# A change to a kernel

A Trainium2 kernel in Tile. Each change is traced through the code before it is run; then its result is given, and at the end why.

## The inputs

From the reference program:

~~~python
D_MODEL = 1024
BATCH = 1
SEQ = 512
DEPTH = 2
N_HEADS = 8
N_KV_HEADS = 2
HEAD_DIM = 64
GQA_GROUP = N_HEADS // N_KV_HEADS
ATTN_WIDTH = N_HEADS * HEAD_DIM
KV_WIDTH = N_KV_HEADS * HEAD_DIM
WINDOW = 128
BLOCK = 128
ROPE_THETA = 500000.0
ROT_DIM = HEAD_DIM // 4
POOL_SIZES = (2, 4, 8, 16)
POOL_WIDTH = D_MODEL // 2
POOL_GROUP = POOL_WIDTH // len(POOL_SIZES)
N_BRANCHES = 2
IN_WIDTH = ATTN_WIDTH + 2 * KV_WIDTH + POOL_WIDTH + N_BRANCHES * D_MODEL
D_FF = 2816
EPS = 1e-6
kernel_name = "hybrid_swa_pool_macaron_encoder"
_drawn_inputs = setup_inputs
def setup_inputs(seed: int = 0) -> dict:
    key = jax.random.key(seed)
    ks = jax.random.split(key, 22)
    L = DEPTH
    return {
        "x": jax.random.normal(ks[0], (BATCH, SEQ, D_MODEL), jnp.float32),
        "ffn1_norm": _gain(ks[1], (L, D_MODEL)),
        "ffn1_w1": _w(ks[2], (L, D_MODEL, D_FF), D_MODEL),
        "ffn1_w3": _w(ks[3], (L, D_MODEL, D_FF), D_MODEL),
        "ffn1_w2": _w(ks[4], (L, D_FF, D_MODEL), D_FF),
        "mix_norm": _gain(ks[5], (L, D_MODEL)),
        "w_in": _w(ks[6], (L, D_MODEL, IN_WIDTH), D_MODEL),
        "b_gate": 0.02 * jax.random.normal(ks[7], (L, N_BRANCHES * D_MODEL), jnp.float32),
        "attn_sink": 0.5 * jax.random.normal(ks[8], (L, N_HEADS), jnp.float32),
        "pool_w": _w(ks[9], (L, len(POOL_SIZES), POOL_GROUP, POOL_GROUP), POOL_GROUP),
        "pool_scale": _gain(ks[10], (L, POOL_WIDTH)),
        "w_branch_attn": _w(ks[11], (L, ATTN_WIDTH, D_MODEL), ATTN_WIDTH),
        "w_branch_pool": _w(ks[12], (L, POOL_WIDTH, D_MODEL), POOL_WIDTH),
        "w_out": _w(ks[13], (L, D_MODEL, D_MODEL), D_MODEL),
        "ffn2_norm": _gain(ks[14], (L, D_MODEL)),
        "ffn2_w1": _w(ks[15], (L, D_MODEL, D_FF), D_MODEL),
        "ffn2_w3": _w(ks[16], (L, D_MODEL, D_FF), D_MODEL),
        "ffn2_w2": _w(ks[17], (L, D_FF, D_MODEL), D_FF),
        "final_norm": _gain(ks[18], (D_MODEL,)),
    }
def setup_inputs(seed=0):
    import zlib
    import numpy as np
    out = dict(_drawn_inputs(seed))
    spreads = {}
    factors = {'b_gate': 8.0, 'attn_sink': 25.66}
    for name, (base, spread) in spreads.items():
        noise = np.random.default_rng([zlib.crc32(name.encode()), seed]).standard_normal(out[name].shape)
        drawn = base * np.exp(spread * noise) if base else spread * noise
        out[name] = __import__('jax').numpy.asarray(drawn.astype(out[name].dtype))
    for name, factor in factors.items():
        out[name] = (out[name] * factor).astype(out[name].dtype)
    return out
~~~

## The kernel

This version passes the check below. Lines that stand in the diff are not repeated here, as marked.

~~~python
from contextlib import ExitStack
import numpy as np
import concourse.bass as bass
import concourse.tile as tile
from concourse import mybir
from concourse._compat import with_exitstack
F32 = mybir.dt.float32
F32R = mybir.dt.float32r
AF = mybir.ActivationFunctionType
ALU = mybir.AluOpType
AX = mybir.AxisListType
PSUM = bass.MemoryType.PSUM
P = 128
D = 1024
S = 512
DEPTH = 2
KD = D // P
NT = S // P
H = 8
HD = 64
KVH = 2
GRP = H // KVH
AW = H * HD
KVW = KVH * HD
PW = D // 2
PG = 4
POOLS = (2, 4, 8, 16)
DFF = 2816
KF = DFF // P
ROT = HD // 4
HALF = ROT // 2
WINDOW = 128
# ... lines 33 to 42 stand in the diff
_COLS = {}
def _layout():
    _COLS["g1", 0] = (0, KD)
    _COLS["ident"] = (KD, P)
    at = KD + P
    for l in range(DEPTH):
        for name, n in (("g1", KD), ("gm", KD), ("g2", KD), ("bg", 2 * KD), ("ps", PG), ("sk", H)):
            if (name, l) not in _COLS:
                _COLS[name, l] = (at, n)
                at += n
    for name, n in (("cos", NT * HALF), ("sin", NT * HALF), ("ic", PG * 2 * HALF), ("mask", 3 * P)):
        _COLS[name] = (at, n)
        at += n
    return at
NCOLS = _layout()
@with_exitstack
def encoder_kernel(ctx, tc, x, vec, gfin, w1a, w3a, w2a, w_in, pool_w, w_ba, w_bp, w_out, w1b, w3b, w2b, out):
# ... lines 60 to 66 stand in the diff
    pp = ctx.enter_context(tc.tile_pool(name="pp", bufs=8, space=PSUM))
    counter = [0]
    def uniq(s):
        counter[0] += 1
# ... lines 71 to 78 stand in the diff
        return ap.bitcast(F32)
    vt = cst.tile([P, NCOLS], F32, name="vt")
    first = KD + P
    nc.scalar.dma_start(out=vt[:, :first], in_=vec[:, :first])
    ones = cst.tile([P, P], F32R, name="ones")
    nc.vector.memset(f(ones), 1.0)
    warm = sm.tile([P, 1], F32, tag="warm", name="warm", bufs=1)
    nc.scalar.activation(warm, f(ones)[:, :1], AF.Sigmoid)
    identr = cst.tile([P, P], F32R, name="identr")
    def col(key, i=0, n=1):
        at = _COLS[key][0] + i
        return vt[:, at : at + n]
    ident = col("ident", 0, P)
    blank = tmp(F32R)
    nc.gpsimd.memset(f(blank), 0.0)
    idle = bank()
    for _ in range(WARM):
        nc.tensor.matmul(idle, lhsT=ones, rhs=blank, start=True, stop=True)
    nsk = cst.tile([P, DEPTH * H], F32, name="nsk")
    def tables():
        nc.scalar.dma_start(out=vt[:, first:], in_=vec[:, first:])
# ... lines 100 to 145 stand in the diff
    def ksteps(k0, k1, step=KC):
        return [(k, min(step, k1 - k)) for k in range(k0, k1, step)]
# ... lines 148 to 156 stand in the diff
                        piece(wsrc(w3, k, n, 0, 256))
# ... lines 158 to 170 stand in the diff
    C_KV, C_P, C_GA, C_GB = AW, AW + 2 * KVW, AW + 2 * KVW + PW, AW + 2 * KVW + PW + D
    for l in range(DEPTH):
        plan_ffn(w1a[l], w3a[l], w2a[l], l == 0, False)
        wi = w_in[l]
        for k, n in ksteps(0, KD, 2):
            piece(wsrc(wi, k, n, 0, 512))
        plan_pair(wi, C_KV)
        for c in range(2):
            plan_pair(wi, C_P + 256 * c)
        for c in range(4):
            plan_pair(wi, C_GA + 256 * c)
            if c == 3:
                piece([(0, P, (PG, P), pool_w[l].rearrange("g c d -> c g d"))])
        for c in range(4):
            if c == 0:
                for e in range(ATT_GB):
                    plan_pair(wi, C_GB + 256 * e)
            if c >= ATT_GB:
                plan_pair(wi, C_GB + 256 * c)
            piece(wsrc(w_bp[l], 0, 4, 256 * c, 256))
            rows = w_ba[l].rearrange("(g r d) c -> g d r c", g=KVH, r=GRP)
            piece([(g * HD, (g + 1) * HD, (GRP, 256), rows[g][:, :, 256 * c : 256 * (c + 1)]) for g in range(KVH)])
        for c in range(4):
            plan_pair(w_out[l], 256 * c)
        plan_ffn(w1b[l], w3b[l], w2b[l], False, l == DEPTH - 1)
    def mm3(ps, lh, ll, rh, rl, start, stop):
        nc.tensor.matmul(ps, lhsT=lh, rhs=rh, start=start, stop=False)
        nc.tensor.matmul(ps, lhsT=lh, rhs=rl, start=False, stop=False)
        nc.tensor.matmul(ps, lhsT=ll, rhs=rh, start=False, stop=stop)
    def pair(us, k0=0, k1=KD, between=None):
        ps = [bank(), bank()]
        for k, n in ksteps(k0, k1):
            wh, wl = weights()
            for j in range(n):
                if between is not None:
                    between()
                uh, ul = us[k + j - k0]
                for t in range(2):
                    c = slice(t * P, (t + 1) * P)
                    first, last = k + j == k0, k + j == k1 - 1
                    mm3(ps[t], wh[:, j, c], wl[:, j, c], uh, ul, first, last)
        return ps
# ... lines 213 to 225 stand in the diff
    class Norm:
        def __init__(self):
            self.acc = None
        def add(self, src, eng=None):
            if self.acc is None:
                self.acc = sm.tile([P, 512], F32, tag="acc", name=uniq("acc"), bufs=1)
                nc.scalar.activation(self.acc, src, AF.Square)
            else:
                sq = tmp()
                nc.scalar.activation(sq, src, AF.Square)
                (eng or nc.vector).tensor_tensor(out=self.acc, in0=self.acc, in1=sq, op=ALU.add)
        def split(self):
            self.h, self.l = tmp(F32R), tmp(F32R)
            split_sb(self.acc, self.h, self.l)
        def root(self, r, total, n):
            v, s, t = tmp()[:, :n], tmp()[:, :n], tmp()[:, :n]
            nc.vector.tensor_scalar(v, total, 1.0 / D, EPS, ALU.mult, ALU.add)
            nc.scalar.activation(s, v, AF.Sqrt)
            nc.vector.reciprocal(out=r, in_=s)
            nc.vector.tensor_tensor(out=t, in0=r, in1=r, op=ALU.mult)
            nc.vector.tensor_tensor(out=t, in0=t, in1=v, op=ALU.mult)
            nc.vector.tensor_scalar(t, t, -0.5, 1.5, ALU.mult, ALU.add)
            nc.vector.tensor_tensor(out=r, in0=r, in1=t, op=ALU.mult)
        def rows(self):
            ps = bank()
            nc.tensor.matmul(ps, lhsT=ones, rhs=self.h, start=True, stop=False)
            nc.tensor.matmul(ps, lhsT=ones, rhs=self.l, start=False, stop=True)
            r = sm.tile([P, 512], F32, tag="rrow", name=uniq("rrow"), bufs=1)
            self.root(r, ps, 512)
            return r
        def cols(self):
            ps = bank()
            for t in range(NT):
                c = slice(t * P, (t + 1) * P)
                nc.tensor.matmul(ps[:, 2 * t : 2 * t + 2], lhsT=self.h[:, c], rhs=ones[:, :2], start=True, stop=False)
                nc.tensor.matmul(ps[:, 2 * t : 2 * t + 2], lhsT=self.l[:, c], rhs=ones[:, :2], start=False, stop=True)
            r = sm.tile([P, NT], F32, tag="rcol", name=uniq("rcol"), bufs=2)
            self.root(r, ps[:, : 2 * NT].rearrange("p (t e) -> p t e", e=2)[:, :, 0], NT)
            return r
    xs = []
    for k in range(KD):
# ... lines 267 to 275 stand in the diff
        for k, n in ksteps(0, KD, 2):
# ... lines 277 to 283 stand in the diff
                uh, ul = us[k + j]
                for b in range(2):
                    for t in range(2):
                        c = slice(t * P, (t + 1) * P)
                        mm3(ps[b][t], w[b][0][:, j, c], w[b][1][:, j, c], uh, ul, k + j == 0, k + j == KD - 1)
        return us, norm, ps
    def residual(k, ps, scale, gain):
        if scale == 1.0:
            nc.vector.tensor_tensor(out=xs[k], in0=ps, in1=xs[k], op=ALU.add)
        else:
            nc.vector.scalar_tensor_tensor(out=xs[k], in0=ps, scalar=scale, in1=xs[k], op0=ALU.mult, op1=ALU.add)
        if gain is not None:
            u = gained(xs[k], col(gain, k))
# ... lines 297 to 303 stand in the diff
            ta = []
            for t in range(2):
                a = tmp()
                nc.vector.tensor_tensor(out=a, in0=p[t], in1=r, op=ALU.mult)
                s = tmp()
                nc.scalar.activation(s, a, AF.Sigmoid)
                nc.vector.tensor_tensor(out=a, in0=a, in1=s, op=ALU.mult)
                nc.vector.tensor_tensor(out=a, in0=a, in1=r, op=ALU.mult)
                ta.append(a)
            return ta
        def gated(p, ta, gs):
# ... lines 315 to 347 stand in the diff
        for e in range(2):
# ... lines 349 to 361 stand in the diff
        ps = [[bank() for _ in range(NT)] for _ in range(2)]
        for e in range(2):
            for k, n in ksteps(f0, f1 - KC, 2):
                wh, wl = weights()
                for j in range(n):
                    gh, gl = gs[k + j - f0]
                    for t in range(NT):
                        c = slice(t * P, (t + 1) * P)
                        mm3(ps[e][t], gh[:, c], gl[:, c], wh[:, j, :], wl[:, j, :], k + j == f0, False)
        tail = []
        for e in range(2):
            tail.append([w for _ in ksteps(f1 - KC, f1, 2) for w in weights()])
        for t in range(NT):
            c = slice(t * P, (t + 1) * P)
            ss = sm.tile([P, 2], F32, tag="ss", name=uniq("ss"))
            for e in range(2):
                for k in range(KC):
                    gh, gl = gs[f1 - KC + k - f0]
                    mm3(ps[e][t], gh[:, c], gl[:, c], *tail[e][k], False, k == KC - 1)
                v = xn[t][e]
                nc.vector.scalar_tensor_tensor(out=v, in0=ps[e][t], scalar=0.5, in1=v, op0=ALU.mult, op1=ALU.add)
                sq = tmp()
                nc.scalar.activation(sq, v, AF.Square, accum_out=ss[:, e : e + 1])
                nc.vector.tensor_tensor(out=v, in0=v, in1=gf[e], op=ALU.mult)
            tot, r = (sm.tile([P, 1], F32, tag=n, name=uniq(n)) for n in ("tot", "rf"))
            nc.vector.tensor_tensor(out=tot, in0=ss[:, 0:1], in1=ss[:, 1:2], op=ALU.add)
            Norm().root(r, tot, 1)
            nc.vector.tensor_scalar(xn[t][0], xn[t][0], r, None, ALU.mult)
            nc.sync.dma_start(out=out[c, :512], in_=xn[t][0])
            nc.scalar.activation(xn[t][1], xn[t][1], AF.Copy, scale=r)
            nc.scalar.dma_start(out=out[c, 512:], in_=xn[t][1])
    def mixer(l, us, norm, gain):
        norm.split()
        pq = [bank() for _ in range(NT)]
        for k, n in ksteps(0, KD, 2):
            wh, wl = weights()
            for j in range(n):
                uh, ul = us[k + j]
                for t in range(NT):
                    c = slice(t * P, (t + 1) * P)
                    first, last = k + j == 0, k + j == KD - 1
                    mm3(pq[t], uh[:, c], ul[:, c], wh[:, j, :], wl[:, j, :], first, last)
# ... lines 404 to 410 stand in the diff
            t1, t2 = view[:, :, :HALF], view[:, :, HALF:ROT]
            m = [sm.tile([P, 8, HALF], F32, tag="rope", name=uniq("rope"), bufs=8)[:, :n, :] for _ in range(4)]
            for o, a, b in ((m[0], t1, c), (m[1], t2, s), (m[2], t2, c), (m[3], t1, s)):
                nc.vector.tensor_tensor(out=o, in0=a, in1=b, op=ALU.mult)
            nc.vector.tensor_tensor(out=t1, in0=m[0], in1=m[1], op=ALU.subtract)
            nc.vector.tensor_tensor(out=t2, in0=m[2], in1=m[3], op=ALU.add)
        qs = [[], []]
        for t in range(NT):
# ... lines 419 to 425 stand in the diff
                nc.vector.tensor_tensor(out=v[:, :, 1, :], in0=src, in1=f(v[:, :, 0, :]), op=ALU.subtract)
                qs[g].append(q)
        pk = [bank() for _ in range(NT)]
        for k, n in ksteps(0, KD):
            wh, wl = weights()
            for j in range(n):
                uh, ul = us[k + j]
                for t in range(NT):
# ... lines 434 to 441 stand in the diff
            for g in range(KVH):
                src = pk[t][:, P + g * HD : P + (g + 1) * HD]
                hi, lo = (vs[g][:, t * P + e * HD : t * P + (e + 1) * HD] for e in (g, 1 - g))
                nc.scalar.activation(hi, src, AF.Copy, scale=rc[:, t : t + 1])
                nc.vector.scalar_tensor_tensor(
                    out=lo, in0=src, scalar=rc[:, t : t + 1], in1=f(hi), op0=ALU.mult, op1=ALU.subtract
                )
        ks = []
        for t in range(NT):
# ... lines 451 to 457 stand in the diff
            for u in range(2):
                nc.vector.tensor_tensor(out=v[:, :, 1, u, :], in0=kv, in1=f(v[:, :, 0, u, :]), op=ALU.subtract)
            ks.append(q)
        pls, wins = [], []
        def finish(n):
            for _ in range(n):
                g = len(pls)
                w = POOLS[g]
                s, a = wins.pop(0)
                o = tmp()
                nc.vector.scalar_tensor_tensor(
                    out=o, in0=s[:, PAD : PAD + S], scalar=1.0 / w, in1=a[:, PAD : PAD + S], op0=ALU.mult, op1=ALU.subtract
                )
                e = w // 2
                for side, at in ((0, 0), (1, S - e)):
                    ic = col("ic", (g * 2 + side) * HALF, e)
                    z = sm.tile([P, HALF], F32, tag="edge", name=uniq("edge"), bufs=4)[:, :e]
                    nc.vector.tensor_tensor(out=z, in0=s[:, PAD + at : PAD + at + e], in1=ic, op=ALU.mult)
                    nc.vector.tensor_tensor(out=o[:, at : at + e], in0=z, in1=a[:, PAD + at : PAD + at + e], op=ALU.subtract)
                pls.append(split_sb(o))
        for c in range(2):
            ps = pair(us)
            if c == 0:
                r = norm.rows()
            for t in range(2):
                g = 2 * c + t
                w = POOLS[g]
                n = S + 2 * PAD
                a = tmp(n=n)
                nc.gpsimd.memset(a[:, :PAD], 0.0)
                nc.gpsimd.memset(a[:, PAD + S :], 0.0)
                nc.vector.tensor_tensor(out=a[:, PAD : PAD + S], in0=ps[t], in1=r, op=ALU.mult)
                s = a
                lo, hi = 1, n
                b = tmp(n=n)
                nc.gpsimd.tensor_tensor(out=b[:, lo:hi], in0=a[:, lo - 1 : hi - 1], in1=a[:, lo:hi], op=ALU.add)
                s = b
                m = 1
                while 2 * m < w:
                    lo, hi = lo + m, hi - m
                    b = tmp(n=n)
                    nc.gpsimd.tensor_tensor(out=b[:, lo:hi], in0=s[:, lo - m : hi - m], in1=s[:, lo + m : hi + m], op=ALU.add)
                    s, m = b, 2 * m
                wins.append((s, a))
            if c == 0:
                finish(2)
        kt = [[None, None], [None, None]]
        qt = [None] * H
        def turn_k(g, e):
            ps = bank()
# ... lines 508 to 532 stand in the diff
            q = qt[h][:, i * P : (i + 1) * P]
            keys = slice(j0 * P, j1 * P)
            nc.tensor.matmul(ps[:, :n], lhsT=q, rhs=kt[g][0][:, keys], start=True, stop=False)
# ... lines 536 to 542 stand in the diff
                scalar=LEAST,
                op0=ALU.add,
                op1=ALU.max,
                accum_out=live[h]["m"][:, i : i + 1],
            )
            if i == NT - 1:
                softmax(h)
        def softmax(h):
            m, nm, den, es, s = (live[h][n] for n in ("m", "nm", "den", "es", "s"))
            k = l * H + h
            nc.vector.tensor_scalar(nm, m, -(HD**-0.5), nsk[:, k : k + 1], ALU.mult, ALU.min)
# ... lines 554 to 560 stand in the diff
            nc.scalar.activation(es, nm, AF.Exp, bias=col(("sk", l), h))
            nc.vector.tensor_tensor(out=den, in0=den, in1=es, op=ALU.add)
# ... lines 563 to 569 stand in the diff
        def turn(h, z):
            j = order[z]
            s = live[h]["s"]
            i0, i1 = span(j)
# ... lines 574 to 582 stand in the diff
        def values(h):
            g, i4 = divmod(h, GRP)
            pts = live.pop(h)["pts"]
            po = bank()
            for z, j in enumerate(order):
                i0, i1 = span(j)
                n = (i1 - i0) * P
                q = slice(i0 * P, i1 * P)
                c = slice(j * P, (j + 1) * P)
                ph, pl = pts[z]
# ... lines 593 to 599 stand in the diff
            nc.vector.tensor_tensor(out=o, in0=po[rows, :], in1=o, op=ALU.add)
            live["out"] = nc.scalar.activation(at_h[i4][rows, :], o, AF.Copy)
            nc.vector.tensor_tensor(out=at_l[i4][rows, :], in0=o, in1=f(at_h[i4][rows, :]), op=ALU.subtract)
        heads = [g * GRP + i for i in range(GRP) for g in range(KVH)]
        steps = []
        for n in range(H + 2):
            if n == 0:
                steps += [(turn_k, 0, 0), (turn_k, 0, 1), (turn_q, heads[0]), (turn_k, 1, 0), (turn_k, 1, 1)]
            if n < H - 1:
                steps.append((turn_q, heads[n + 1]))
            if n < H:
                steps += [(scores, heads[n], i) for i in range(NT)]
            if 0 <= n - 2 < H:
                steps.append((values, heads[n - 2]))
            if 0 <= n - 1 < H:
                steps += [(turn, heads[n - 1], z) for z in range(NT)]
        total, slots, done = len(steps), (4 + ATT_GB) * KD - ATT_WAIT, [-ATT_WAIT, 0]
        def attend():
            done[0] += 1
            while done[1] * slots < done[0] * total and done[1] < total:
                fn, *a = steps[done[1]]
                fn(*a)
                done[1] += 1
        mix = []
        gates = []
# ... lines 625 to 631 stand in the diff
                with tc.issue_after(live["max"].ins):
                    finish(1)
            if c == 3:
                wh, wl = weights()
                for g in range(PG):
                    ps = bank()
                    mm3(ps, wh[:, g, :], wl[:, g, :], pls[g][0], pls[g][1], True, True)
# ... lines 639 to 645 stand in the diff
        for _ in range(ATT_GB):
            gate_b(attend)
        zs = []
        for c in range(4):
            if c >= ATT_GB:
                gate_b()
            with tc.issue_after(live["out"].ins):
                for t in range(2):
                    k = 2 * c + t
                    nc.scalar.activation(gbs[k], gbs[k], AF.Sigmoid, bias=col(("bg", l), KD + k))
                    nc.scalar.activation(gates[k], gates[k], AF.Sigmoid, bias=col(("bg", l), k))
            yp = pair(mix, 0, 4)
            for t in range(2):
                nc.vector.tensor_tensor(out=gbs[2 * c + t], in0=yp[t], in1=gbs[2 * c + t], op=ALU.mult)
            ya = pair(list(zip(at_h, at_l)), 0, 4)
            for t in range(2):
                a = gates[2 * c + t]
                nc.vector.tensor_tensor(out=a, in0=ya[t], in1=a, op=ALU.mult)
                nc.vector.tensor_tensor(out=a, in0=a, in1=gbs[2 * c + t], op=ALU.add)
                zs.append(split_sb(a))
        nx["us"], nx["norm"] = [], Norm()
        for c in range(4):
            ps = pair(zs)
            for t in range(2):
                residual(2 * c + t, ps[t], 1.0, gain)
        return nx["us"], nx["norm"]
# ... lines 672 to 681 stand in the diff
def _tables():
    freq = np.float32(1.0) / (np.float32(THETA) ** (np.arange(0, ROT, 2, dtype=np.float32) / np.float32(ROT)))
    ang = np.arange(S, dtype=np.float32)[:, None] * freq[None, :]
    fold = lambda a: a.reshape(NT, P, HALF).transpose(1, 0, 2).reshape(P, NT * HALF)
    ic = np.ones((PG, 2, HALF), np.float32)
    t = np.arange(S)
    for g, w in enumerate(POOLS):
        cnt = np.clip(t + w // 2, 0, S) - np.clip(t - w // 2, 0, S)
        ic[g, 0, : w // 2] = 1.0 / cnt[: w // 2]
        ic[g, 1, : w // 2] = 1.0 / cnt[S - w // 2 :]
    q = np.arange(P)[:, None]
    k = np.arange(3 * P)[None, :] - P
    mask = np.where(np.abs(q - k) <= WINDOW, 0.0, NEG)
    rows = np.broadcast_to(ic.reshape(1, -1), (P, PG * 2 * HALF))
    return [a.astype(np.float32) for a in (fold(np.cos(ang)), fold(np.sin(ang)), rows, mask)]
def kernel(**inputs):
    import concourse.bacc as _bacc
    import concourse.tile as _tile
    from concourse.bass_utils import run_bass_kernel_spmd as _run
    a = {k: np.ascontiguousarray(v) for k, v in inputs.items()}
    fold = lambda v: v.reshape(-1, P).T
    cols = [fold(a["ffn1_norm"][0]), np.eye(P, dtype=np.float32)]
    for l in range(DEPTH):
        cols += [fold(a["ffn1_norm"][l])] if l else []
        cols += [fold(a[n][l]) for n in ("mix_norm", "ffn2_norm", "b_gate", "pool_scale")]
        cols.append(np.broadcast_to(a["attn_sink"][l][None, :], (P, H)))
    vec = np.ascontiguousarray(np.concatenate(cols + _tables(), axis=1))
    send = {"x": np.ascontiguousarray(a["x"].reshape(S, D).T), "vec": vec, "gfin": a["final_norm"]}
    send.update({n: a[n] for n in _WEIGHTS})
    nc = _bacc.Bacc("TRN2", target_bir_lowering=False, num_devices=1)
    arrays, args = {}, []
    for name, v in send.items():
        arrays[f"in_{name}_dram"] = v
        args.append(nc.dram_tensor(f"in_{name}_dram", v.shape, mybir.dt.from_np(v.dtype), kind="ExternalInput").ap())
    args.append(nc.dram_tensor("out_0_dram", (S, D), F32, kind="ExternalOutput").ap())
    with _tile.TileContext(nc) as tc:
        encoder_kernel(tc, *args)
    r = _run(nc, [arrays], core_ids=[0])
    return r.results[0]["out_0_dram"].reshape(1, S, D)
~~~

## The check

Each version is built for the chip and then run in the instruction-level simulator with its race detector on. The run must end, and the outputs must be finite and agree with the reference within bounds. A version can fail by a data race, a semaphore race, a deadlock, NaN or inf, wrong values, a read of memory that it has not written, or a refusal by the build. The simulator fills memory that was never written with NaN and refuses most reads of bytes that still belong to an earlier tile. Tile gives a tile its slot at its first write; tiles of one tag take their slots in the order in which the code first writes them, while other ready work may be reordered; a deadlock over slots is found when the kernel is built.

## Change 1, to the kernel above

~~~diff
--- before.py
+++ after.py
@@ -33,10 +33,15 @@
 THETA = 500000.0
 EPS = 1e-6
 PAD = 16
+HT = S // 2
+ACTS = 22
+RAWS = 9
+SPLITS = 4
 NEG = -1e30
 LEAST = -3e38
 KC = 4
-HALVES = ((0, 12), (12, 22))
+LEAD = 9
+PORTIONS = ((0, 6), (6, 14), (14, 22))
 ATT_WAIT = 4
 ATT_GB = 4
 WARM = 9
@@ -60,7 +65,7 @@
     nc = tc.nc
     cst = ctx.enter_context(tc.tile_pool(name="cst", bufs=1))
     xp = ctx.enter_context(tc.tile_pool(name="xp", bufs=1))
-    act = ctx.enter_context(tc.tile_pool(name="act", bufs=56))
+    act = ctx.enter_context(tc.tile_pool(name="act", bufs=ACTS))
     wp = ctx.enter_context(tc.tile_pool(name="wp", bufs=4))
     tp = ctx.enter_context(tc.tile_pool(name="tp", bufs=2))
     sm = ctx.enter_context(tc.tile_pool(name="sm", bufs=4))
@@ -71,8 +76,19 @@
         return f"{s}_{counter[0]}"
     def bank(shape=(P, 512)):
         return pp.tile(list(shape), F32, tag="bank", name=uniq("bank"))
-    def slot(dt=F32, n=512):
-        return act.tile([P, n], dt, tag="slot", name=uniq("slot"))
+    def big(dt=F32R):
+        return act.tile([P, 1024], dt, tag="big", name=uniq("big"))
+    def two(dt=F32R, pool=None):
+        t = (pool or big)(dt)
+        return t[:, :512], t[:, 512:]
+    pending = {}
+    def slot(dt=F32, key="any"):
+        if key in pending:
+            return pending.pop(key)
+        a, pending[key] = two(dt)
+        return a
+    def raw_tile(dt=F32):
+        return wp.tile([P, 1024], dt, tag="raw", name=uniq("raw"), bufs=RAWS)
     def tmp(dt=F32, n=512):
         return tp.tile([P, n], dt, tag="tmp", name=uniq("tmp"), bufs=8)
     def f(ap):
@@ -100,46 +116,55 @@
         nc.vector.tensor_copy(out=identr, in_=ident)
         for l in range(DEPTH):
             nc.vector.tensor_scalar(nsk[:, l * H : (l + 1) * H], col(("sk", l), 0, H), -1.0, None, ALU.mult)
-    specs = []
+    uses = []
+    events = {}
     held = set()
-    state = {"load": 0, "split": 0, "use": 0}
-    raws, parts = {}, {}
-    LOAD_AHEAD, SPLIT_AHEAD = 4, 2
+    state = {"use": 0, "event": -LEAD}
+    raws, parts, loaded = {}, {}, set()
+    def event(at, fn, *args):
+        events.setdefault(max(at, -LEAD), []).append((fn, args))
     def piece(parts_of):
-        specs.append(parts_of)
-    def do_load(i):
-        raw = wp.tile([P, 1024], F32, tag="raw", name=uniq("raw"), bufs=3)
-        for lo, hi, shape, src in specs[i]:
+        i = len(uses)
+        uses.append(parts_of)
+        event(i - 4, do_load, i, parts_of)
+        event(i - 2, do_split, i)
+    def load(raw, parts_of):
+        for lo, hi, shape, src in parts_of:
             k, c = shape
             nc.sync.dma_start(out=raw[lo:hi, : k * c].rearrange("p (k c) -> p k c", k=k), in_=src)
-        raws[i] = raw
+    def do_load(i, parts_of):
+        if i not in loaded:
+            loaded.add(i)
+            raws[i] = raw_tile()
+            load(raws[i], parts_of)
     def do_split(i):
+        if i in parts:
+            return
         raw = raws.pop(i)
-        k, c = specs[i][0][2]
-        n = k * c
+        k, c = uses[i][0][2]
         if i in held:
             parts[i] = [split_sb(raw[:, j * c : (j + 1) * c]) for j in range(k)]
             return
-        wh = wp.tile([P, 1024], F32R, tag="wh", name=uniq("wh"), bufs=3)
-        wl = wp.tile([P, 1024], F32R, tag="wl", name=uniq("wl"), bufs=3)
+        halve(i, raw, k, c)
+    def halve(i, raw, k, c):
+        n = k * c
+        wh = wp.tile([P, 1024], F32R, tag="wh", name=uniq("wh"), bufs=SPLITS)
+        wl = wp.tile([P, 1024], F32R, tag="wl", name=uniq("wl"), bufs=SPLITS)
         nc.scalar.activation(wh[:, :n], raw[:, :n], AF.Copy)
         nc.vector.tensor_tensor(out=wl[:, :n], in0=raw[:, :n], in1=f(wh[:, :n]), op=ALU.subtract)
         parts[i] = (
             wh[:, :n].rearrange("p (k c) -> p k c", k=k),
             wl[:, :n].rearrange("p (k c) -> p k c", k=k),
         )
-    def ahead():
-        while state["load"] < min(len(specs), state["use"] + LOAD_AHEAD):
-            do_load(state["load"])
-            state["load"] += 1
-        while state["split"] < min(len(specs), state["use"] + SPLIT_AHEAD):
-            do_split(state["split"])
-            state["split"] += 1
+    def upto(i):
+        while state["event"] <= i:
+            for fn, args in events.pop(state["event"], []):
+                fn(*args)
+            state["event"] += 1
     def weights():
         i = state["use"]
-        ahead()
+        upto(i)
         state["use"] += 1
-        ahead()
         return parts.pop(i)
     def wsrc(w, k0, kn, c0, cn):
         return [(0, P, (kn, cn), w[k0 * P : (k0 + kn) * P, c0 : c0 + cn].rearrange("(k p) c -> p k c", p=P))]
@@ -148,9 +173,40 @@
     def plan_pair(w, c0, k0=0, k1=KD):
         for k, n in ksteps(k0, k1):
             piece(wsrc(w, k, n, c0, 256))
+    def plan_seven(w1, w3, c0):
+        i = len(uses)
+        uses.extend([None] * 7)
+        t = {}
+        def fetch(name, w, k):
+            t[name] = raw_tile()
+            load(t[name], wsrc(w, k, KC, c0, 256))
+        def combine(out, a, op, b):
+            if out not in t:
+                t[out] = raw_tile()
+            nc.vector.tensor_tensor(out=t[out], in0=t[a], in1=t[b], op=op)
+        def ready(j, name):
+            halve(i + j, t[name], KC, 256)
+        event(i - 8, fetch, "21", w3, 0)
+        event(i - 8, fetch, "22", w3, KC)
+        event(i - 7, fetch, "11", w1, 0)
+        event(i - 6, fetch, "12", w1, KC)
+        event(i - 4, combine, "s3", "11", ALU.subtract, "21")
+        event(i - 3, combine, "21", "21", ALU.add, "22")
+        event(i - 3, ready, 0, "11")
+        event(i - 2, combine, "11", "11", ALU.subtract, "21")
+        event(i - 1, ready, 1, "12")
+        event(i, ready, 2, "11")
+        event(i, combine, "12", "12", ALU.add, "11")
+        event(i + 1, ready, 3, "21")
+        event(i + 2, ready, 4, "s3")
+        event(i + 3, ready, 5, "12")
+        event(i + 4, ready, 6, "22")
     def plan_ffn(w1, w3, w2, first, last):
-        for f0, f1 in HALVES:
+        for f0, f1 in PORTIONS:
             for c in range(f0 // 2, f1 // 2):
+                if f0:
+                    plan_seven(w1, w3, c * 256)
+                    continue
                 if first and c == 0:
                     for k, n in ksteps(0, KD, 2):
                         piece(wsrc(w1, k, n, 0, 256))
@@ -158,13 +214,13 @@
                     continue
                 plan_pair(w1, c * 256)
                 plan_pair(w3, c * 256)
-            if last and f0:
+            if last and f1 == KF:
                 for k0, k1 in ((f0, f1 - KC), (f1 - KC, f1)):
                     for e in range(2):
                         for k, n in ksteps(k0, k1, 2):
                             piece(wsrc(w2, k, n, e * 512, 512))
                             if k1 == f1:
-                                held.add(len(specs) - 1)
+                                held.add(len(uses) - 1)
                 continue
             for d in range(KD // 2):
                 plan_pair(w2, d * 256, f0, f1)
@@ -213,13 +269,13 @@
     def turned(ps, half):
         nc.tensor.matmul(ps, lhsT=half, rhs=identr, start=True, stop=True)
     def split_sb(src, hi=None, lo=None):
-        hi = slot(F32R) if hi is None else hi
-        lo = slot(F32R) if lo is None else lo
+        if hi is None:
+            hi, lo = two()
         nc.scalar.activation(hi, src, AF.Copy)
         nc.vector.tensor_tensor(out=lo, in0=src, in1=f(hi), op=ALU.subtract)
         return hi, lo
     def gained(src, g):
-        hi, lo = slot(F32R), slot(F32R)
+        hi, lo = two()
         nc.scalar.activation(hi, src, AF.Copy, scale=g)
         nc.vector.scalar_tensor_tensor(out=lo, in0=src, scalar=g, in1=f(hi), op0=ALU.mult, op1=ALU.subtract)
         return hi, lo
@@ -267,9 +323,8 @@
         xs.append(xp.tile([P, 512], F32, name=f"x{k}"))
         nc.sync.dma_start(out=xs[k], in_=x[k * P : (k + 1) * P, :])
         if k % 2 == 0:
-            while state["load"] < (2, 2, 3, 3)[k // 2]:
-                do_load(state["load"])
-                state["load"] += 1
+            for i in range((2, 2, 3, 3)[k // 2]):
+                do_load(i, uses[i])
     def opening():
         us, norm = [], Norm()
         ps = [[bank(), bank()], [bank(), bank()]]
@@ -277,7 +332,7 @@
             for j in range(n):
                 us.append(gained(xs[k + j], col(("g1", 0), k + j)))
                 if j == 0:
-                    ahead()
+                    upto(state["use"])
             w = [weights(), weights()]
             for j in range(n):
                 norm.add(xs[k + j], nc.gpsimd)
@@ -297,7 +352,7 @@
             nx["us"].append(u)
             nx["norm"].add(xs[k])
     nx = {}
-    def ffn(us, norm, gain, ups=None):
+    def ffn(us, norm, g, gain, ups=None):
         r = None
         late = []
         def gate(p):
@@ -315,33 +370,137 @@
             for t in range(2):
                 nc.vector.tensor_tensor(out=ta[t], in0=p[t], in1=ta[t], op=ALU.mult)
                 gs.append(split_sb(ta[t]))
-        for hf, (f0, f1) in enumerate(HALVES):
-            last = hf == len(HALVES) - 1
+        for f0, f1 in PORTIONS:
+            last = f1 == KF
             gs = []
             for c in range(f0 // 2, f1 // 2):
-                if c == 0:
+                if f0:
+                    seven(forms, gs)
+                elif c == 0:
                     late = ups or [pair(us), pair(us)]
-                    continue
-                pa = pair(us)
-                if late:
+                elif c == 1:
+                    pa = pair(us)
                     norm.split()
                     r = norm.rows()
                     gated(late[1], gate(late[0]), gs)
-                    late = []
-                ta = gate(pa)
-                gated(pair(us), ta, gs)
-                if last and gain is None and c - f0 // 2 < NT:
-                    natural(c - f0 // 2)
+                    ta = gate(pa)
+                    gated(pair(us), ta, gs)
+                    forms, steps = factors(g, r)
+                else:
+                    ta = gate(pair(us, between=steps))
+                    gated(pair(us, between=steps), ta, gs)
             if last and gain is None:
+                for t in range(NT):
+                    natural(t)
                 closing(gs, f0, f1)
                 return None, None
             if last:
                 nx["us"], nx["norm"] = [], Norm()
             for d in range(KD // 2):
-                ps = pair(gs, f0, f1)
+                ps = pair(gs, f0, f1, None if f0 else steps)
+                if not f0 and d == KD // 2 - 1:
+                    steps(True)
                 for t in range(2):
                     residual(2 * d + t, ps[t], 0.5, gain if last else None)
         return nx["us"], nx["norm"]
+    def factors(g, r):
+        b = {}
+        forms = {}
+        def scaled(k, t):
+            n = f"{1 + k // KC}{1 + t}"
+            if n not in b:
+                b[n] = big()
+            c = slice(t * HT, (t + 1) * HT)
+            nc.vector.scalar_tensor_tensor(
+                out=f(b[n])[:, k % KC * HT : (k % KC + 1) * HT], in0=xs[k][:, c], scalar=col(g, k), in1=r[:, c],
+                op0=ALU.mult, op1=ALU.mult,
+            )
+        def combine(out, x, op, y):
+            if out not in b:
+                b[out] = big()
+            nc.vector.tensor_tensor(out=f(b[out]), in0=f(b[x]), in1=f(b[y]), op=op)
+        def ready(n):
+            hi, lo = big(), b.pop(n)
+            nc.scalar.activation(hi, f(lo), AF.Copy)
+            nc.vector.tensor_tensor(out=lo, in0=f(lo), in1=f(hi), op=ALU.subtract)
+            forms[n] = [v.rearrange("p (k c) -> p k c", k=KC) for v in (hi, lo)]
+        todo = [(scaled, k, t) for k in range(KD) for t in range(2)]
+        todo += [
+            (combine, "t1", "12", ALU.subtract, "11"),
+            (ready, "11"),
+            (combine, "t2", "t1", ALU.subtract, "22"),
+            (combine, "t4", "21", ALU.add, "t2"),
+            (ready, "21"),
+            (ready, "t2"),
+            (ready, "t1"),
+            (combine, "12", "22", ALU.subtract, "12"),
+            (ready, "12"),
+            (ready, "22"),
+            (ready, "t4"),
+        ]
+        first = len(todo) - 11
+        calls = [0]
+        def steps(rest=False):
+            calls[0] += 1
+            n = calls[0] - 1
+            for _ in range(len(todo) if rest else 1 if n < 16 or n % 2 else 0):
+                if todo:
+                    fn, *a = todo.pop(0)
+                    fn(*a)
+        return forms, steps
+    def seven(forms, gs):
+        def product(ps, b, start):
+            wh, wl = weights()
+            bh, bl = forms[b]
+            for k in range(KC):
+                for t in range(2):
+                    c = slice(t * P, (t + 1) * P)
+                    o = ps[:, t * HT : (t + 1) * HT]
+                    last = k == KC - 1
+                    nc.tensor.matmul(
+                        o, lhsT=wh[:, k, c], rhs=bh[:, k, :], start=start and k + t == 0, stop=False, skip_group_check=True
+                    )
+                    nc.tensor.matmul(o, lhsT=wh[:, k, c], rhs=bl[:, k, :], start=False, stop=False, skip_group_check=True)
+                    nc.tensor.matmul(o, lhsT=wl[:, k, c], rhs=bh[:, k, :], start=False, stop=last, skip_group_check=True)
+        def kept(ps):
+            v = tmp()
+            nc.scalar.activation(v, ps, AF.Copy)
+            return v
+        def silu(a):
+            s = tmp()
+            nc.scalar.activation(s, a, AF.Sigmoid)
+            nc.vector.tensor_tensor(out=a, in0=a, in1=s, op=ALU.mult)
+        gh, gl = (big().rearrange("p (s h c) -> p s h c", s=2, h=2) for _ in range(2))
+        def hidden(h, v):
+            src, hi, lo = v.rearrange("p (s c) -> p s c", s=2), gh[:, :, h, :], gl[:, :, h, :]
+            nc.scalar.activation(hi, src, AF.Copy)
+            nc.vector.tensor_tensor(out=lo, in0=src, in1=f(hi), op=ALU.subtract)
+        x, y, z = bank(), bank(), bank()
+        product(x, "11", True)
+        p1 = kept(x)
+        product(z, "21", True)
+        a1 = tmp()
+        nc.vector.tensor_tensor(out=a1, in0=z, in1=p1, op=ALU.add)
+        silu(a1)
+        product(x, "t2", False)
+        u2 = kept(x)
+        product(y, "t1", True)
+        p5 = kept(y)
+        product(x, "12", False)
+        u3 = kept(x)
+        b2 = p5
+        nc.vector.tensor_tensor(out=b2, in0=u3, in1=p5, op=ALU.add)
+        product(y, "22", False)
+        a2 = u2
+        nc.vector.tensor_tensor(out=a2, in0=y, in1=u2, op=ALU.add)
+        silu(a2)
+        product(x, "t4", False)
+        nc.vector.tensor_tensor(out=a1, in0=x, in1=a1, op=ALU.mult)
+        hidden(0, a1)
+        nc.vector.tensor_tensor(out=b2, in0=b2, in1=a2, op=ALU.mult)
+        hidden(1, b2)
+        for s in range(2):
+            gs.append(tuple(v[:, s, :, :].rearrange("p h c -> p (h c)") for v in (gh, gl)))
     xn, gf = [], []
     def natural(t):
         halves = []
@@ -349,13 +508,13 @@
             ps = bank()
             for k in range(KD // 2):
                 nc.tensor.transpose(ps[:, k * P : (k + 1) * P], xs[e * (KD // 2) + k][:, t * P : (t + 1) * P], ident)
-            v = slot()
+            v = slot(key="xn")
             nc.scalar.activation(v, ps, AF.Copy)
             halves.append(v)
         xn.append(halves)
         if t == 0:
             for e in range(2):
-                v = slot()
+                v = slot(key="gf")
                 nc.sync.dma_start(out=v, in_=gfin[e * 512 : (e + 1) * 512].partition_broadcast(P))
                 gf.append(v)
     def closing(gs, f0, f1):
@@ -404,7 +563,7 @@
         rc = norm.cols()
         qn = []
         for t in range(NT):
-            q = slot()
+            q = slot(key="qn")
             nc.scalar.activation(q, pq[t], AF.Copy, scale=rc[:, t : t + 1])
             qn.append(q)
         def rope(view, n, c, s):
@@ -419,7 +578,7 @@
             tabs = [col(n, t * HALF, HALF)[:, None, :].broadcast_to([P, H, HALF]) for n in ("cos", "sin")]
             rope(qn[t].rearrange("p (h d) -> p h d", h=H), H, *tabs)
             for g in range(KVH):
-                q = slot(F32R)
+                q = slot(F32R, f"qs{g}")
                 v = q.rearrange("p (h e d) -> p h e d", h=GRP, e=2)
                 src = qn[t].rearrange("p (h d) -> p h d", h=H)[:, g * GRP : (g + 1) * GRP, :]
                 nc.scalar.activation(v[:, :, 0, :], src, AF.Copy)
@@ -434,8 +593,8 @@
                     c = slice(t * P, (t + 1) * P)
                     first, last = k + j == 0, k + j == KD - 1
                     mm3(pk[t][:, :256], uh[:, c], ul[:, c], wh[:, j, :], wl[:, j, :], first, last)
-        kn = slot()
-        vs = [slot(F32R) for _ in range(KVH)]
+        kn = tmp()
+        vs = two()
         for t in range(NT):
             c = slice(t * P, (t + 1) * P)
             nc.scalar.activation(kn[:, c], pk[t][:, :P], AF.Copy, scale=rc[:, t : t + 1])
@@ -451,7 +610,7 @@
             kv = kn[:, t * P : (t + 1) * P].rearrange("p (g d) -> p g d", g=KVH)
             tabs = [col(n, t * HALF, HALF)[:, None, :].broadcast_to([P, KVH, HALF]) for n in ("cos", "sin")]
             rope(kv, KVH, *tabs)
-            q = slot(F32R)
+            q = slot(F32R, "ks")
             v = q.rearrange("p (g e u d) -> p g e u d", g=KVH, e=2, u=2)
             for u in range(2):
                 nc.scalar.activation(v[:, :, 0, u, :], kv, AF.Copy)
@@ -508,25 +667,28 @@
             for t in range(NT):
                 at = (g * 2 + e) * P
                 turned(ps[:, t * P : (t + 1) * P], ks[t][:, at : at + P])
-            kt[g][e] = slot(F32R)
+            kt[g][e] = slot(F32R, "kt")
             nc.scalar.activation(kt[g][e], ps, AF.Copy)
         def turn_q(h):
             g, i = divmod(h, GRP)
             ps = bank()
             for t in range(NT):
                 turned(ps[:, t * P : (t + 1) * P], qs[g][t][:, i * P : (i + 1) * P])
-            qt[h] = slot(F32R)
+            qt[h] = slot(F32R, "qt")
             nc.scalar.activation(qt[h], ps, AF.Copy)
-        offs = {1: 0, 2: 384, 0: 768, 3: 1024}
+        offs = {1: (0, 0), 2: (0, 384), 0: (1, 0), 3: (1, 256)}
         at_h, at_l = [None] * GRP, [None] * GRP
         live = {}
+        def block(s, i, at, n):
+            part, o = offs[i]
+            return s[part][:, o + at : o + at + n]
         def span(i):
             return max(0, i - 1), min(NT, i + 2)
         def scores(h, i):
             g = h // GRP
             if i == 0:
                 live[h] = {n: sm.tile([P, NT], F32, tag=n, name=uniq(n)) for n in ("m", "nm", "den", "es")}
-                live[h]["s"] = tp.tile([P, 1280], F32, tag="s", name=uniq("s"), bufs=2)
+                live[h]["s"] = raw_tile(), tmp()
             j0, j1 = span(i)
             n = (j1 - j0) * P
             ps = bank()
@@ -536,7 +698,7 @@
             nc.tensor.matmul(ps[:, :n], lhsT=q, rhs=kt[g][1][:, keys], start=False, stop=True)
             at = 0 if i else P
             live["max"] = nc.vector.tensor_tensor_reduce(
-                out=live[h]["s"][:, offs[i] : offs[i] + n],
+                out=block(live[h]["s"], i, 0, n),
                 in0=ps[:, :n],
                 in1=col("mask", at, n),
                 scale=1.0,
@@ -554,7 +716,7 @@
             for i in range(NT):
                 j0, j1 = span(i)
                 n = (j1 - j0) * P
-                v = s[:, offs[i] : offs[i] + n]
+                v = block(s, i, 0, n)
                 nc.scalar.activation(
                     v, v, AF.Exp, bias=nm[:, i : i + 1], scale=HD**-0.5, accum_out=den[:, i : i + 1]
                 )
@@ -563,7 +725,7 @@
             nc.vector.reciprocal(out=den, in_=den)
             for i in range(NT):
                 j0, j1 = span(i)
-                v = s[:, offs[i] : offs[i] + (j1 - j0) * P]
+                v = block(s, i, 0, (j1 - j0) * P)
                 nc.vector.tensor_scalar(v, v, den[:, i : i + 1], None, ALU.mult)
             live[h] = {"s": s, "pts": []}
         order = (0, 3, 1, 2)
@@ -574,9 +736,9 @@
             n = (i1 - i0) * P
             ps = bank()
             for i in range(i0, i1):
-                at = offs[i] + (j - span(i)[0]) * P
-                nc.tensor.transpose(ps[:, (i - i0) * P : (i - i0 + 1) * P], s[:, at : at + P], ident)
-            ph, pl = slot(F32R), slot(F32R)
+                at = (j - span(i)[0]) * P
+                nc.tensor.transpose(ps[:, (i - i0) * P : (i - i0 + 1) * P], block(s, i, at, P), ident)
+            ph, pl = two()
             nc.scalar.activation(ph[:, :n], ps[:, :n], AF.Copy)
             nc.vector.tensor_tensor(out=pl[:, :n], in0=ps[:, :n], in1=f(ph[:, :n]), op=ALU.subtract)
             live[h]["pts"].append((ph, pl))
@@ -593,7 +755,7 @@
                 nc.tensor.matmul(po[:, q], lhsT=vs[g][:, c], rhs=ph[:, :n], start=z == 0, stop=False)
                 nc.tensor.matmul(po[:, q], lhsT=vs[g][:, c], rhs=pl[:, :n], start=False, stop=z == NT - 1)
             if at_h[i4] is None:
-                at_h[i4], at_l[i4] = slot(F32R), slot(F32R)
+                at_h[i4], at_l[i4] = two(F32R, raw_tile)
             rows, rest = (slice(e * HD, (e + 1) * HD) for e in (g, 1 - g))
             o = tmp()[rows, :]
             nc.scalar.activation(o, po[rest, :], AF.Copy)
@@ -625,7 +787,7 @@
         for c in range(4):
             ps = pair(us, between=attend)
             for t in range(2):
-                y = slot()
+                y = slot(key="y")
                 nc.vector.tensor_tensor(out=y, in0=ps[t], in1=r, op=ALU.mult)
                 gates.append(y)
             if c in (1, 2):
@@ -639,7 +801,7 @@
                     mix.append(gained(ps, col(("ps", l), g)))
         def gate_b(between=None):
             for p in pair(us, between=between):
-                a = slot()
+                a = slot(key="gb")
                 nc.vector.tensor_tensor(out=a, in0=p, in1=r, op=ALU.mult)
                 gbs.append(a)
         gbs = []
@@ -672,10 +834,10 @@
     us, norm, ups = opening()
     tables()
     for l in range(DEPTH):
-        us, norm = ffn(us, norm, ("gm", l), ups)
+        us, norm = ffn(us, norm, ("g1", l), ("gm", l), ups)
         ups = None
         us, norm = mixer(l, us, norm, ("g2", l))
-        us, norm = ffn(us, norm, ("g1", l + 1) if l + 1 < DEPTH else None)
+        us, norm = ffn(us, norm, ("g2", l), ("g1", l + 1) if l + 1 < DEPTH else None)
 _WEIGHTS = [
     "ffn1_w1", "ffn1_w3", "ffn1_w2", "w_in", "pool_w", "w_branch_attn", "w_branch_pool", "w_out", "ffn2_w1", "ffn2_w3", "ffn2_w2",
 ]
~~~

### Trace

1. The hunks in order.
- Constants: `ACTS = 22`, `RAWS = 9`, `SPLITS = 4`, `LEAD = 9`, and three `PORTIONS`.
- Pool `act`: 56 slots of 2 KiB become 22 slots of 4 KiB under tag "big". `two` gives both halves, and `slot` pairs halves by key.
- Loader: event table; raw, wh and wl have 9, 4 and 4 bufs. `plan_seven` adds weight combinations.
- `plan_ffn` and `held`: new piece order.
- `split_sb` and `gained`: one big per hi/lo pair.
- Opening: `do_load(i, uses[i])` and `upto`.
- `ffn`: three portions, `factors`, `seven`, and `natural` moved ahead of `closing`.
- Mixer: keyed slots, `kn` in tmp, scores in a raw tile plus a tmp, `at_h`/`at_l` in raw tiles.
- Calls pass the gain key `g`.

2. Space. The changed tags were 112 + 12 + 24 + 10 = 158 KiB. They are now 88 + 36 + 32 = 156 KiB, and the growth is negative.

3. Is the seven-product algebra right? Weights: "s3" = A11-A21, "21" = A21+A22 = S1, "11" = A11-S1 = -S2, "12" = A12-S2 = S4. At i-3 `ready, 0, "11"` reads A11 before the i-2 overwrite. Inputs: t1 = B12-B11, t2 = -T2, t4 = B21-T2 = -T4, "12" = B22-B12. Products: x = P1, then P1+P6 (both signs negative), then +P7, then -P4, giving C21. z+p1 = C11. u3+p5 = C22. y = P5+P3, and y+u2 = C12. `a1` becomes silu(C11)·C21 and `b2` becomes C22·silu(C12). These are the gated halves, and `hidden` places them by token half h. It holds.

4. PSUM flags in `product`. `start=start and k + t == 0` clears the whole bank once. The t=1 half then finds clear bits and overwrites, which is the idiom that the Trainium skill's PSUM page gives for two groups with disjoint columns in one bank. Later products with `start` False find set bits and add. No fault.

5. Do `factors` read xs after a residual has changed it? The 16 `scaled` entries run one per call for n < 16. Chunk c == 2 makes 8 + 8 = 16 calls, so all come before `residual(0, ...)`. The remaining 11 read only b tiles. The four w2 pairs make 24 calls, 12 of them odd, and 12 ≥ 11. Closed.

6. wh/wl over 4 bufs. At tick i+4 of a block, parts 4, 5, 6 and the next block's 0 are live, which is 4. In the opening, u to u+3 is 4. Both fit. Raw tiles in steady state: at i-1 there are 21, 22, 11, 12, s3 and the next 21, 22, which is 7. In attention: 4 `at` tiles + 2 scores + at most 3 loads = 9. Fits.

7. big slots in the feed-forward. Portion 0: us 8 + gs 4 + scaled 4 = 16, later gs 6 + forms 14 = 20. Portions 1 and 2: forms 14 + four blocks of 2 = 22, exactly full. Closing: gs 8 + xn 4 + gf 1 + held 8 = 21. All fit 22.

8. big slots in the mixer. us is 8 tiles, read until the last `gate_b(attend)`. `qs` is 8 halves, so 4 tiles; a group's tiles are read by `turn_q` of all four of its heads. vs is 1, kt is 2. `pls` is one big each through `split_sb(o)`, and 2 exist after `finish(2)`.

9. Attend steps: total = 4 + 8 + 32 + 8 + 32 = 84, slots = 8·8 - 4 = 60, `done` starts at -4. Numbering: steps 1-6 are turn_k/turn_q, 7-10 scores h0, 11 turn_q, 12-15 scores h1, 16-19 turn h0, 20 turn_q, 21-24 scores, 25 values h0, 26-29 turn h1. (Here h0, h1 index `heads`.) After gate pair c = 0, done = 4 and 6 steps have run. After c = 1, done = 12: 16·60 = 960 < 1008 and 17·60 = 1020, so 17 steps.

10. Live bigs after c = 1: us 8, qs 4, vs 1, kt 2, qt 1 (the first qt tile ended with scores h1), pls 2, pts 2, y 2. That is 22. Then `finish(1)` needs a 23rd for the next `split_sb(o)`.

11. Could later ready work free a slot? The old pool needs the same question: after c = 3 the old count is us 16 + qs 8 + vs 2 + kt 4 + y 8 + pls or mix 8 + pts 8 + at 2 + qt 2 = 58 against 56. There, `values` of the head whose four turns (steps 36-39) are complete needs only a bank to finish reading its 8 pts halves, so it can release them. That resolves the excess. In the new case head h0 has only two of four pts tiles, and steps 18 and 19 need bigs whose first writes come after the blocked one. So that escape is shut.

12. Other releases. The live qt tile holds heads[2] and heads[3], so it needs scores of heads[3], from step 31. Before those come, in bank order, the c = 2 pair (2 banks held, since their y is blocked), steps 18 and 19 (2, ph blocked), values h0 (1, half done), and turns 26-28 (3). That is 8 of 8 banks, and none drains. us frees only after gate_b, whose banks come later still. qs needs further qt tiles, later bigs.

13. Does the finding lean on this interleaving alone? Drop qt and pts completely. Once c = 2 is reached with its `finish(1)`: us 8 + qs 4 + vs 1 + kt 2 + y 3 + pls 4 = 22. The y tile for c = 3 is a 23rd, and turning each head also needs qt and pts. After c = 3 the program-order total is about 28 bigs, and relief by one head's pts (4) leaves about 24. Moving `at` to raw and `kn` to tmp gives no further relief here, for these sums are already without them. The shortage stands on any order.

14. Remaining places. Keyed halves come in even numbers (qn 4, qs0 4, qs1 4, ks 4, kt 4, qt 8, y 8, gb 8, xn 8, gf 2), so no stale pending half crosses layers. tmp: wins 4 + scores 2 + o 1 = 7 of 8. The closing sequence of w2 pieces matches `plan_ffn`: (14,18), then (18,22).

15. Weighing. The arithmetic, flags and loader close. The big pool does not: in the first mixer the gate phase needs a 23rd tile while every one of the 22 waits on work behind it. It is met when slots are assigned, before any value is computed. Forecast: the build finds a deadlock over "big" slots in the mixer.

Verdict before the run: it deadlocks (chance of passing: 7 in 100).

### Result

The version deadlocked.

~~~text
DeadlockException: Deadlock detected!
Tile big_690_4369 (needed by I-4370, InstActivation from kernel.py::742) is waiting for a slot of tag 'big' of pool 'act' (bufs=22); all of that tag's slots are held by big_446_3132, big_448_3138, big_458_3207, big_460_3214, big_470_3283, big_472_3290, big_482_3359, big_484_3366, big_515_3536, big_516_3539, big_525_3566, big_526_3569, big_542_3699, big_582_3876, big_586_3887, big_613_4017, big_618_4049, big_621_4075, big_638_4143, big_656_4227, big_660_4238, big_688_4357.
Tile bank_713_4439 (needed by I-4440, InstMatmult from kernel.py::697) is waiting for a slot of tag 'bank' of pool 'pp' (bufs=8); all of that tag's slots are held by bank_661_4241, bank_662_4242, bank_689_4366, bank_691_4378, bank_698_4405, bank_699_4406, bank_703_4413, bank_705_4420.
If the tiles on a line above must be live at the same time, raise bufs= for their tag or give some of them another tag.
  line 879, in kernel: with _tile.TileContext(nc) as tc:
~~~

## Trying a fix

Steps 10 to 13 found the shortage. One detail differs: line 742, which needs `big_690_4369`, writes `ph` in `turn`, not the tile of `finish(1)`. All 22 slots are held, and line 697, in `scores`, waits behind eight held banks.

~~~diff
--- before.py
+++ after.py
@@ -661,5 +661,5 @@
             if c == 0:
                 finish(2)
-        kt = [[None, None], [None, None]]
+        kt = [two(F32R, raw_tile) for _ in range(KVH)]
         qt = [None] * H
         def turn_k(g, e):
@@ -668,5 +668,4 @@
                 at = (g * 2 + e) * P
                 turned(ps[:, t * P : (t + 1) * P], ks[t][:, at : at + P])
-            kt[g][e] = slot(F32R, "kt")
             nc.scalar.activation(kt[g][e], ps, AF.Copy)
         def turn_q(h):
@@ -776,5 +775,5 @@
             if 0 <= n - 1 < H:
                 steps += [(turn, heads[n - 1], z) for z in range(NT)]
-        total, slots, done = len(steps), (4 + ATT_GB) * KD - ATT_WAIT, [-ATT_WAIT, 0]
+        total, slots, done = len(steps), KD - ATT_WAIT, [-ATT_WAIT, 0]
         def attend():
             done[0] += 1
~~~

Attention now ends inside the first gate pair, before any `y`. Its peak is us 8, qs 4, vs 1, qt 2, pts 4, pls 2: 21 of 22. Raw reaches exactly 9: loads 2, kt 2, scores 2, at 3. Later, gates and mix need 20. No pool grows. The risks are the full raw count, left-out lines, and wrong values or a closing fault hidden behind the deadlock; success is still likelier. Chance of passing: 77 in 100.

The patched version was refused by the build.

~~~text
DOES NOT COMPILE: [INTERNAL_ERROR] [NCC_INLA001] Unhandled exception with message: === BIR verification failed ===
Reason: Instruction output is consumed by FP32r matmult I-930 but is not rounded to FP32r
Instruction: I-518
Opcode: TensorScalarPtr
Instruction Source: (TensorScalarPtr: I-518)Source Kernel "kernel:"File "kernel.py",line 414
Output index: 0
Argument AP:
Access Pattern: [[1024,128],[1,256]]
Offset: 0
Memory Location: {big_95_517}@SB<0,41056>(128x4096)#Internal DebugInfo: <big_95_517||[128, 1024]>
[cut]
~~~

### A second try, on top of the first

The first fault is gone: slot assignment finished, and a fault that the deadlock hid now shows. The build refuses I-518, line 414, the `scalar_tensor_tensor` of `scaled`. It writes 256 columns of `big_95_517` in float32, while matmul I-930 reads that tile as FP32r; the message's end is cut. Change 1 set this off in `factors`: `ready` takes `lo` from `b.pop(n)`, so one tile is both unrounded work space and the `rhs` of `product`. Rounding `scaled` would lose bits that the lo part must carry. Each `ready` instead needs a fresh F32R pair and a purely F32 source, which also covers the same slip in `combine`. Counted through `todo`, the tiles reach 15 in `ready` of "t4", plus gs 6: 21 of 22. Afterwards forms hold 14, as before.

~~~diff
--- before.py
+++ after.py
@@ -410,18 +410,16 @@
             n = f"{1 + k // KC}{1 + t}"
             if n not in b:
-                b[n] = big()
+                b[n] = big(F32)
             c = slice(t * HT, (t + 1) * HT)
             nc.vector.scalar_tensor_tensor(
-                out=f(b[n])[:, k % KC * HT : (k % KC + 1) * HT], in0=xs[k][:, c], scalar=col(g, k), in1=r[:, c],
+                out=b[n][:, k % KC * HT : (k % KC + 1) * HT], in0=xs[k][:, c], scalar=col(g, k), in1=r[:, c],
                 op0=ALU.mult, op1=ALU.mult,
             )
         def combine(out, x, op, y):
             if out not in b:
-                b[out] = big()
-            nc.vector.tensor_tensor(out=f(b[out]), in0=f(b[x]), in1=f(b[y]), op=op)
+                b[out] = big(F32)
+            nc.vector.tensor_tensor(out=b[out], in0=b[x], in1=b[y], op=op)
         def ready(n):
-            hi, lo = big(), b.pop(n)
-            nc.scalar.activation(hi, f(lo), AF.Copy)
-            nc.vector.tensor_tensor(out=lo, in0=f(lo), in1=f(hi), op=ALU.subtract)
+            hi, lo = split_sb(b.pop(n), big(), big())
             forms[n] = [v.rearrange("p (k c) -> p k c", k=KC) for v in (hi, lo)]
         todo = [(scaled, k, t) for k in range(KD) for t in range(2)]
~~~

Every tile that `product` reads from `forms` is now written only as F32R by `split_sb`, and the work tiles are read only as F32. The extra tile lives for one `ready`, with a peak of 21 of 22, and no pool grows. The first patch's counts stand. What remains is a further refusal by the build or values that neither run reached; the printed algebra and flags hold, so passing is likelier. Chance of passing: 82 in 100.

The patched version passed the check.

The run confirms that both patches together cure both faults; it was not run on a chip. The interleaving over `4 + ATT_GB` gate pairs is given up: attention sits in the first pair, and `issue_after` puts each later `finish(1)` behind the last scores. No run tested the `kt` move alone. The first cause's "Steps 10 to 13 found the shortage" credits too much: step 12's "half done" tiles can be released one by one.

## Why change 1 failed

Tiles of a tag are first written in code order. In attention, the 22 holders were 8 `us`, 4 `qs`, 1 `vs`, 2 `kt`, 1 `qt`, 2 `y`, 3 `pls` and `big_688`, the second head's first `pts` tile. Only its `values` would free that one, and its bank is created after the `scores` bank that waits. Of the held banks, 661 and 662 wait for the c = 2 `y`, 698 and 699 for the c = 3 `y`, and 689, 691, 703 and 705 for attention's tiles. The roles are recounted from the code. Before the change, 56 half-size slots gave the drain enough room.

The second fault has its own rule, from the build: an output that an FP32r matmul consumes must be rounded to FP32r. Its verifier refused the tile's earlier float32 write although `ready` later overwrites it. The original lines had kept within that rule by writing their hi and lo parts as F32R to separate tiles, as `split_sb` does. The build does not refuse every float32 write to such a tile: the constant memsets of `f(ones)` and `f(blank)` passed.

On a chip. The build stops while the instructions are being ordered, so no program exists and nothing reaches a chip.

The trace in hindsight. The forecast was right in pool and phase, but the blocked tile was wrong. Step 10's 22 is a sound count.

Step 11, "So that escape is shut", and step 12, "half done ... none drains", are false: `values` reads `pts` one z at a time, so its first two z's free two tiles. `finish(1)` then got `big_660`, and steps 18 and 19 got theirs. The stop came at step 27, one head later.

Step 13, "The shortage stands on any order", goes too far: its sum puts `qs`, `kt` and 3 `y` together. In the patched version attention ends before the first `y`; with `kt` still in `big`, that order peaks at 23 by count, one over, and no run shows whether the drain would absorb it. Step 15's "every one of the 22 waits" fails at `finish(1)`.

No step asked whether `factors` may write float32 into a tile that a matmul reads as FP32r, the fault that the deadlock hid.

To carry over. When tiles are repacked into fewer, larger slots, walk each tag in code order and free a tile at its last single read, even inside a half-finished accumulation. Then check that the consumer that frees the next slot can still get its PSUM bank. Keep computed float32 work values in other tiles than those that an FP32r matmul reads.
